# A change to a kernel

A Trainium2 kernel in raw Bass. Each change is traced through the code before it is run; then its result is given, and at the end why.

## The inputs

From the reference program:

~~~python
D_MODEL = 1024
BATCH = 1
SEQ = 256
DEPTH = 4
N_MIXERS = 3
HEAD_DIM = 64
RMS_EPS = 1e-6
NSA_HEADS = 16
NSA_GROUPS = 4
NSA_REP = NSA_HEADS // NSA_GROUPS
NSA_KV = NSA_GROUPS * HEAD_DIM
CMP_BLOCK = 32
CMP_STRIDE = 16
CMP_HIDDEN = 256
SLC_BLOCK = 64
SLC_TOPK = 16
WINDOW = 512
WIN_QBLOCK = 128
NSA_Q_CHUNK = 64
NSA_IN = NSA_HEADS * HEAD_DIM + 6 * NSA_KV + 3 * NSA_HEADS
NSA_SPLITS = [NSA_HEADS * HEAD_DIM + i * NSA_KV for i in range(7)]
MOBA_HEADS = 16
MOBA_BLOCK = 256
MOBA_TOPK = 3
MOBA_Q_CHUNK = 32
CONV_WIDTH = 3
D_FF = -(-8 * D_MODEL // (3 * 256)) * 256
DEPTH_2 = 2
GRID_W = 64
CTX_LEN = 256
Q_BLOCK = 128
ROPE_THETA = 10000.0
LN_EPS = 1e-5
D_FF_2 = 4 * D_MODEL
MLA_HEADS = 8
MLA_Q_RANK = 512
MLA_KV_RANK = 256
MLA_NOPE = 128
MLA_ROPE = 64
MLA_V = 128
NA_HEADS = 16
NA_HEAD_DIM = D_MODEL // NA_HEADS
NA_WIN_ROWS = 8
NA_WIN_COLS = 16
GQA_HEAD_DIM = 128
GQA_Q_HEADS = D_MODEL // GQA_HEAD_DIM
GQA_KV_HEADS = GQA_Q_HEADS // 4
def setup_inputs(seed=0):
    out = dict(first_inputs(seed))
    for name, value in second_inputs(seed + 1).items():
        if name != "x":
            out[name + "_2"] = value
    return out
def setup_inputs(seed=0):
    import zlib
    import numpy as np
    out = dict(_drawn_inputs(seed))
    spreads = {}
    factors = {'norm_final': 3.011,
     'nsa_cmp_pos_k': 6.396,
     'mla_q_norm_2': 8.0,
     'mla_kv_norm_2': 8.0,
     'na_b_qkv_2': 8.0,
     'na_rpb_2': 8.0}
    for name, (base, spread) in spreads.items():
        noise = np.random.default_rng([zlib.crc32(name.encode()), seed]).standard_normal(out[name].shape)
        drawn = base * np.exp(spread * noise) if base else spread * noise
        out[name] = __import__('jax').numpy.asarray(drawn.astype(out[name].dtype))
    for name, factor in factors.items():
        out[name] = (out[name] * factor).astype(out[name].dtype)
    return out
~~~

## The kernel

This version passes the check below. Parts that the changes do not touch are left out, as marked.

~~~python
from contextlib import ExitStack
import concourse.bass as bass
from concourse import mybir
from concourse.alu_op_type import AluOpType as ALU
import numpy as np
ACT = mybir.ActivationFunctionType
F32 = mybir.dt.float32
F32R = mybir.dt.float32r
AX_X = mybir.AxisListType.X
P = 128
D = 1024
S = 256
KD = D // P
# ... lines 14 to 16 left out
CMP_BLOCK, CMP_STRIDE, CMP_HIDDEN = 32, 16, 256
N_CMP = (S - CMP_BLOCK) // CMP_STRIDE + 1
CS = 16
D_FF = -(-8 * D // (3 * 256)) * 256
FT = D_FF // P
MLA_H, NOPE, ROPE, MLA_V, Q_RANK, KV_RANK = 8, 128, 64, 128, 512, 256
QR, KR = Q_RANK // P, KV_RANK // P
GRID_W = 64
# ... lines 25 to 29 left out
ADA_CHUNKS = 6
MOD_TILES = 2 * ADA_CHUNKS * KD
MOD_LAST = MOD_TILES - KD
LAT = slice(S, 2 * S)
# ... lines 34 to 54 left out
ADA_GATE = range(2, FT - 3, 2)
ADA_DOWN = (1, 3, 5)
ADA_AT = {"ffn": [*ADA_GATE] + [FT + 2 * k + 1 for k in ADA_DOWN], "moba": (2, 4, 6), "nsa": (0,)}
ADA_EARLY = 4 * len(ADA_AT["ffn"]) + len(ADA_AT["moba"]) + len(ADA_AT["nsa"])
ADA_MLP = [[0, 0, 0, 1, 2, 2, 2, 2] + [1, 1, 1, 1, 2, 2, 2, 2] * 2 + [1, 1, 1] + [0] * 5,
           [0, 0, 0, 0, 1, 1, 1, 1] * 2 + [0] * 16]
def _stream():
    units = [(stage, arg, j) for stage, arg in PROGRAM for j in range(len(WIDTHS[stage]))]
    stream, ada = [("weights", n) for n in range(SLOTS)], 0
    for u in range(U):
        if u + SLOTS < U:
            stream.append(("weights", u + SLOTS))
        if u + 1 < U:
            stage, arg, j = units[u + 1]
            many = int((stage, arg) != ("nsa", 0) and j in ADA_AT.get(stage, ()))
            if stage == "mlp":
                many = ADA_MLP[arg][j]
            for _ in range(many):
                stream.append(("ada", ada))
                ada += 1
    return stream, ada
STREAM, ADA_UNITS = _stream()
STREAM_WIDTHS = [UNIT_WIDTHS[n] if kind == "weights" else D for kind, n in STREAM]
assert ADA_UNITS == MOD_TILES
# ... lines 79 to 93 stand in the diff
    def next(self, name):
        self.n[name] += 1
        return self.n[name] - 1
def halves(width):
    cut = -(-width // (2 * P)) * P
    return slice(0, cut), slice(cut, width)
def program(nc, weights, small, x_t, c_rows, ctx_t, na_bias, na_bv, out_t):
    with ExitStack() as ctx:
        def sem(name):
            return ctx.enter_context(nc.semaphore(name))
        def sb(name, shape, dt=F32):
            return ctx.enter_context(nc.sbuf_tensor(name, shape, dt))
        w_hi = sb("w_hi", [P, SLOTS, UC], F32R)
        w_lo_at = nc.sbuf_base
        w_lo = sb("w_lo", [P, SLOTS, UC], F32R)
        w_raw = nc.alloc_sbuf_tensor_at("w_raw", [P, SLOTS, UC], F32, offset=w_lo_at)
        X = sb("X", [P, KD, 2 * S])
        a_both = sb("a_both", [P, 2, KD, 2 * S], F32R)
        a_hi, a_lo = a_both[:, 0], a_both[:, 1]
        hid_both = sb("hid_both", [P, 2, FT * S], F32R)
        hid_hi, hid_lo = hid_both[:, 0], hid_both[:, 1]
        hid_f32 = [nc.alloc_sbuf_tensor_at(f"hid_f32_{j}", [P, FT * S], F32, offset=nc.sbuf_base - (2 - j) * FT * S * 4)
                   for j in range(2)]
# ... lines 117 to 125 left out
        sm = sb("sm", [P, N_SMALL])
        mod = sb("mod", [P, MOD_TILES, 2])
        gate = sb("gate", [P, 2, 3 * HEADS])
        k_cmp = sb("k_cmp", [P, 2, 2 * CS])
# ... lines 130 to 133 left out
        alpha_g, alpha_b = sb("alpha_g", [P, KD]), sb("alpha_b", [P, KD])
        spare = sb("spare", [P, 1])
        stat = sb("stat", [P, S // P])
        r_row = sb("r_row", [P, S])
        ln_stat = sb("ln_stat", [P, 3, 4])
        low_stat = sb("low_stat", [P, 2, 4])
        cmp_max = sb("cmp_max", [P, 2 * HEADS])
        cmp_sum = sb("cmp_sum", [P, 2 * HEADS])
        q_sb, k_sb = qk[:, 0:KD], qk[:, KD:2 * KD]
        sq_sum = p_ring[:, 0, 0:S]
        ln_sum, ln_sq = p_ring[:, 2, :], p_ring[:, 1, :]
        y_acc = q_sb
        k_hi, k_lo = qk_r[:, 0:KD], qk_r[:, KD:2 * KD]
        ps = ctx.enter_context(nc.psum_tensor("ps", [P, 8, 512], F32))
        BANK = {"A": 0, "D": 2, "E": 4}
        products = ps[:, 5:7, :].rearrange("p a (b n) -> p (a b) n", n=S)
        STAT, T0, O0 = 7, 3, 5
        MLA_S = (0, 1, 2, 7)
        PAIR_S, PAIR_T, PAIR_O = ((0, 1), (6, 7)), (4, 5), (2, 3)
        CMP_BANK = 7
        CMP_SUM = (5, 6)
        MEAN, TOK, SPREAD = 4, 5, 6
        STREAM_BANKS = [(4, 5, 5), (7, 6, 6)]
# ... lines 157 to 163 stand in the diff
        mid_ready = sem("mid_ready")
        taken = {r: sem(f"taken_{r}") for r in "ADE"}
        c_loaded, c_late_loaded, ada_landed = sem("c_loaded"), sem("c_late_loaded"), [sem("ada_landed0"), sem("ada_landed1")]
        ada_sum, c_late_ready = sem("ada_sum"), sem("c_late_ready")
        res_sq, res_acc, sum_done = sem("res_sq"), sem("res_acc"), sem("sum_done")
        std_ready = sem("std_ready")
        ln = {e: sem(f"ln_{e}") for e in ("pair", "shift", "squared", "added", "summed", "mean", "totals", "var", "std",
                                          "recip", "spread")}
        recip_ready, spread_done = sem("recip_ready"), sem("spread_done")
        centered, x_norm = sem("centered"), sem("x_norm")
        normed, norm_hi, operand = sem("normed"), sem("norm_hi"), sem("operand")
        hid_f, hid_h, hid_ready = sem("hid_f"), sem("hid_h"), sem("hid_ready")
        low_copied, gate_scaled, silu_done = sem("low_copied"), sem("gate_scaled"), sem("silu_done")
        dve_step, act_step = sem("dve_step"), sem("act_step")
        att = {n: {e: sem(f"{n}_{e}") for e in ("s_ready", "s_taken", "exp_done", "p_ready", "t_ready",
                                                "t_taken", "pv_done", "o_hi", "o_ready")}
               for n in ("nsa0", "nsa1", "moba0", "mla0", "na0")}
        nsa = [{e: sem(f"{e}{j}") for e in ("shifted", "blocks", "blocks_hi", "blocks_ready", "gelu", "gelu_t", "gelu_ready", "cmp_scores",
                                            "cmp_shifted", "cmp_exp", "cmp_p", "cmp_t", "cmp_t_taken")}
               for j in range(2)]
        conv_hi, conv_ready = sem("conv_hi"), sem("conv_ready")
        ctx_loaded, rope_ready, mods_ready = sem("ctx_loaded"), sem("rope_ready"), sem("mods_ready")
        low = {e: sem(f"low_{e}") for e in ("squared", "totals", "std", "recip", "spread")}
        low_high = {e: sem(f"low_high_{e}") for e in "qk"}
        low_split = {e: sem(f"low_split_{e}") for e in "qk"}
        bias_loaded = [sem(f"bias_loaded{i}") for i in range(4)]
        bv_loaded, stored, x_final = sem("bv_loaded"), sem("stored"), sem("x_final")
# ... lines 191 to 219 left out
        def causal_pair(tile, q_tile, k_tile, v_of, first, last, gate_at=None, cmp=None):
# ... lines 221 to 227 left out
            return dict(tile=tile, first=first, last=last, heads=heads, gate=gate_at,
                        rows=[(slice(0, P), col("causal", P, P)), (slice(P, 3 * P), col("causal", 0, 2 * P))],
# ... lines 230 to 248 left out
        def mla_items():
            items = []
            for p in range(MLA_H // 2):
                for part in range(3):
                    for h in (2 * p, 2 * p + 1):
# ... lines 254 to 260 left out
                        none = col("zero")
# ... lines 262 to 303 left out
        NB = 2 * 16 * GROUPS * CS
        blk_hi, blk_lo = hid_hi[:, 0:NB], hid_lo[:, 0:NB]
        kg_hi = hid_hi[:, NB:NB + 2 * GROUPS * CS]
        kg_lo = hid_lo[:, NB:NB + 2 * GROUPS * CS]
        G0 = NB + 2 * GROUPS * CS
# ... lines 309 to 311 left out
        gel = k_sb[0:GROUPS * CS, 4, 0:2 * CMP_HIDDEN]
        GEL_BANK = 4
        c_act = [X[:, KD // 2 * j:KD // 2 * (j + 1), CTX] for j in range(2)]
# ... lines 315 to 328 left out
        conv_z, conv_out = (v_sb[:, 2 * h:2 * h + 2, :].rearrange("p a (b t) -> p (a b) t", b=4) for h in range(2))
        gate_up_slot = [p_ring[:, j, :].rearrange("p (a t) -> p a t", a=2) for j in range(2)]
        low_slot, down_low = p_ring[:, 2, :].rearrange("p (a t) -> p a t", a=2), p_ring[:, 0, S:2 * S]
        down_slot = [p_ring[:, 1, S * h:S * h + S] for h in range(2)]
        norm_slot = [p_ring[:, 2, S * h:S * h + S] for h in range(2)]
        turn_slot = [p_ring[:, 0, S * h:S * h + S] for h in range(2)]
        def mods(layer, chunk, k, s):
            j = (layer * ADA_CHUNKS + chunk) * KD + k
            return mod[:, j, s:s + 1]
        block = ctx.enter_context(nc.Block())
        @block.sync
        def _(sp):
            def load(at):
                kind, n = STREAM[at]
                width = STREAM_WIDTHS[at]
                src = weights[:, at * UC:at * UC + width]
                if kind == "ada":
                    wait(sp, ada_sum, 4 + 2 * (n - 1))
                    if n == ADA_EARLY:
                        sp.wait_ge(att["mla0"]["o_ready"], MLA_H)
                    if n == MOD_LAST:
                        sp.wait_ge(att["na0"]["s_taken"], len(ITEMS["na0"]))
                    sp.dma_start(ada_w[:, n % 2, 0:width], src).then_inc(ada_landed[n % 2], 16)
# ... lines 352 to 359 stand in the diff
                tiles = slice(2 * h, 2 * h + 2)
                sp.wait_ge(x_final, tiles.stop)
                sp.dma_start(out[:, tiles, :], X[:, tiles, LAT]).then_inc(stored, 16)
            sp.wait_ge(stored, 64)
        @block.tensor
        def _(pe):
            cnt = Counts()
            n = dict(tile=0, hid=0, ln=0, chain=0, squares=0, res=0, recip=0, unit=None, fresh=None)
            def mm(out, stationary, moving, start, stop):
                return nc.tensor.matmul(out, stationary, moving, start=start, stop=stop)
            def begin(u):
                wait(pe, lo_split, 2 * u + 1)
                n["unit"] = u
            def weights_at(c):
                u = n["unit"]
                if u is not None and c.stop > halves(UNIT_WIDTHS[u])[0].stop:
                    wait(pe, lo_split, 2 * u + 2)
                    n["unit"] = None
            def wide_tile(out, high, low, xh, both, start, stop):
                if not stop:
                    mm(out, high, both, start, False)
                last = mm(out[:, S:2 * S], low, xh, False, False)
                if stop:
# ... lines 383 to 444 left out
            def residual_sums():
                n["res"] += KD
                pe.wait_ge(res_acc, n["res"])
                for j in range(S // P):
                    last = mm(ps[:, STAT, j:j + 1], sq_sum[:, j * P:(j + 1) * P], ones[:, 0:1], True, True)
                last.then_inc(sum_done, 1)
            def residual_spread():
                n["recip"] += 1
                pe.wait_ge(recip_ready, n["recip"])
                for j in range(S // P):
                    last = mm(ps[:, STAT, j * P:(j + 1) * P], stat[:, j:j + 1].to_broadcast([P, P]), ident, True, True)
# ... lines 456 to 479 left out
            def shift_mean(T):
                pe.wait_ge(ln["pair"], n["ln"] + 1)
                mm(ps[:, STAT, 0:T], ones, ln_sum[:, 0:T], True, True).then_inc(ln["shift"], 1)
            def layer_mean(c, bank):
                n["chain"] += 1
                pe.wait_ge(ln["summed"], n["chain"])
                mm(ps[:, bank, 0:c.stop - c.start], ones, ln_sum[:, c], True, True).then_inc(ln["mean"], 1)
            def layer_totals(c, tok_bank, many):
                n["squares"] += many
                tokens = range((c.stop - c.start) // P)
                for j in tokens:
                    at = c.start + j * P
                    mm(ps[:, tok_bank, j:j + 1], ln_sum[:, at:at + P], ones[:, 0:1], True, True)
                pe.wait_ge(ln["added"], n["squares"])
                for j in tokens:
                    at = c.start + j * P
                    last = mm(ps[:, tok_bank, 4 + j:5 + j], ln_sq[:, at:at + P], ones[:, 0:1], True, True)
                last.then_inc(ln["totals"], 1)
            def layer_spread(first, many, bank, at):
                pe.wait_ge(ln["recip"], n["chain"])
                for j in range(many):
                    last = mm(ps[:, bank, at + j * P:at + (j + 1) * P], ln_stat[:, 2, first + j:first + j + 1].to_broadcast([P, P]),
                              ident, True, True)
# ... lines 503 to 533 left out
            def attention(name):
                a, items = att[name], ITEMS[name]
                for i in range(len(items) + 3):
# ... lines 537 to 550 left out
                    if 0 <= i - 2 < len(items):
# ... lines 552 to 555 left out
                        for to, frm in items[b]["turns"]:
                            last = nc.tensor.transpose(ps[:, T0 + b % 2, to:to + P], p_slot[b % 4][:, frm:frm + P], ident)
# ... lines 558 to 569 left out
            def pair_attention(name, src, beside):
# ... lines 571 to 573 left out
                def out_part(tiles):
# ... lines 575 to 579 left out
                    for k in tiles:
# ... lines 581 to 586 left out
                for i in range(N + 3):
# ... lines 588 to 599 left out
                    if 0 <= b < N:
                        pe.wait_ge(a["p_ready"], b + 1)
                        for e in range(2):
                            if b >= 1:
                                pe.wait_ge(a["t_taken"], 2 * b - 1 + e)
                            for to, frm in items[b]["turns"]:
                                last = nc.tensor.transpose(ps[:, PAIR_T[e], to:to + P], p_pair(name, b)[:, e * W + frm:e * W + frm + P],
                                                           ident)
# ... lines 608 to 626 left out
            WIDE = 4 * GROUPS * CS
            def wide(x, i):
                return x[:, i * GROUPS * CS:(i + 1) * GROUPS * CS].unsqueeze(1).to_broadcast([P, 4, GROUPS * CS])
            def raw_tokens(tt):
                return [(a_hi[:, k, tt * P:tt * P + P], a_lo[:, k, tt * P:tt * P + P]) for k in range(KD)]
            def run_nsa(j):
# ... lines 633 to 640 left out
                N = GROUPS * CS
# ... lines 642 to 662 left out
                for kv in range(2):
                    for m in range(2):
                        c = kv * CMP_HIDDEN + m * P
                        last = nc.tensor.transpose(ps[:, GEL_BANK, (2 * kv + m) * N:(2 * kv + m + 1) * N], gel[:, c:c + P],
                                                   ident[0:N, 0:N])
# ... lines 668 to 687 left out
                for b in range(2):
                    for t in range(2 * REP):
                        c = (b * 2 * REP + t) * 2 * CS
                        last = mm(ps[:, CMP_BANK, c:c + 2 * CS], q_sb[:, t, b * P:(b + 1) * P], k_cmp[:, t // REP, :], True, True)
# ... lines 692 to 699 left out
                def beside(i):
# ... lines 701 to 703 left out
                    if i == 1:
                        pe.wait_ge(nsa[j]["cmp_p"], 1)
                        for g in range(GROUPS):
                            for b in range(2):
                                at = 2 * g + b
                                last = nc.tensor.transpose(ps[:, PAIR_T[at // 4], at % 4 * P:at % 4 * P + P],
                                                           p_cmp[:, (b * HEADS + g * REP) * 32:(b * HEADS + g * REP) * 32 + P], ident)
# ... lines 711 to 808 left out
            def low_sums(i):
                pe.wait_ge(taken["DE"[i]], cnt.n["DE"[i]])
                for j in range(4):
                    last = mm(ps[:, LOW_TOK, 4 * i + j:4 * i + j + 1], low_sq[i][:, j * P:(j + 1) * P], ones[:, 0:1], True, True)
                last.then_inc(low["totals"], 1)
            def low_spread(i):
                pe.wait_ge(low["recip"], i + 1)
                for j in range(4):
                    last = mm(ps[:, LOW_SPREAD, j * P:(j + 1) * P], low_stat[:, i, j:j + 1].to_broadcast([P, P]), ident, True, True)
# ... lines 818 to 890 left out
            pe.wait_ge(small_loaded, 16)
# ... lines 892 to 895 left out
        def _(act):
# ... lines 897 to 901 left out
            def split(u):
                wait(act, landed[u % SLOTS], 16 * (u // SLOTS + 1))
                for c in halves(UNIT_WIDTHS[u]):
                    nc.scalar.copy(w_hi[:, u % SLOTS, c], raw(u, c)).then_inc(hi_split, 1)
# ... lines 906 to 910 left out
            def ahead(u):
                if u + 2 < U:
                    split(u + 2)
# ... lines 914 to 927 left out
            def raw_tile(k, gain):
                r = cnt.next("res")
                if gain is not None:
                    n["tile"] += 1
                    nc.scalar.activation(a_hi[:, k, CTX], X[:, k, LAT], ACT.Copy, scale=gain[:, k:k + 1]).then_inc(norm_hi, 1)
                wait(act, res_acc, r - 1)
                nc.scalar.activation(t_ring[:, r % 2, 0:S], X[:, k, LAT], ACT.Square).then_inc(res_sq, 1)
            def residual_tile(made, k, gain, ring="D"):
                wait(act, taken[ring], made[1] + 1)
                raw_tile(k, gain)
            def ready_sqrt():
                act.wait_ge(act_step, n["step"])
                step(nc.scalar.activation(spare[:, :], col("ones", 0, 1), ACT.Sqrt))
            def residual_deviation():
                n["sum"] += 1
                act.wait_ge(sum_done, n["sum"])
                nc.scalar.activation(stat[:, 0:S // P], ps[:, STAT, 0:S // P], ACT.Sqrt, bias=col("rms_eps"), scale=1.0 / D
                                     ).then_inc(std_ready, 1)
            def mixer_ends(gain, first="D"):
                for i in range(4):
# ... lines 948 to 951 left out
                    for m in range(2):
                        residual_tile(made[m], 2 * i + m, gain, ring)
                    ahead(u)
                residual_deviation()
            def layer_units(cols, T, layer, then=None, first="D"):
# ... lines 957 to 961 left out
                for i in range(4):
# ... lines 963 to 967 left out
                    for k in [[], [0, 1, 2, 3], [4, 5], [6, 7]][i]:
# ... lines 969 to 973 left out
                        nc.scalar.activation(t_ring[:, k % 2, 0:T], X[:, k, cols], ACT.Square).then_inc(ln["squared"], 1)
                act.wait_ge(ln["var"], n["chain"])
                nc.scalar.activation(ln_stat[:, 1, 0:T // P], ln_stat[:, 0, 0:T // P], ACT.Sqrt, bias=col("ln_eps")
# ... lines 977 to 980 left out
                if not then:
                    for k in range(KD):
                        act.wait_ge(x_norm, x0 + k + 1)
                        nc.scalar.activation(X[:, k, cols], X[:, k, cols], ACT.Identity, bias=col("ln2_b", layer * KD + k),
                                             scale=col("ln2_g", layer * KD + k)).then_inc(x_final, 1)
                    return
                for k in range(KD):
# ... lines 988 to 990 left out
                    nc.scalar.activation(t, X[:, k, cols], ACT.Identity, bias=mod_b[:, k, 0:1], scale=mod_g[:, k, 0:1]).then_inc(normed, 1)
                    high_tile(a_hi[:, k, cols], t)
            def stream_layer():
# ... lines 994 to 997 left out
                def square(i, k, c):
                    wait(act, ln["added"], r0 + i - 1)
                    nc.scalar.activation(t_ring[:, i % 2, c], X[:, k, c], ACT.Square).then_inc(ln["squared"], 1)
# ... lines 1001 to 1003 left out
                def deviation(s_):
                    n["chain"] += 1
                    act.wait_ge(ln["var"], n["chain"])
                    nc.scalar.activation(ln_stat[:, 1, 2 * s_:2 * s_ + 2], ln_stat[:, 0, 2 * s_:2 * s_ + 2], ACT.Sqrt, bias=col("ln_eps")
                                         ).then_inc(ln["std"], 1)
                def modulated(k, c, side):
# ... lines 1010 to 1013 left out
                    nc.scalar.activation(t, X[:, k, c], ACT.Identity, bias=mod_b[:, k, side:side + 1], scale=mod_g[:, k, side:side + 1]
# ... lines 1015 to 1027 left out
                split(units[1] + 1)
# ... lines 1029 to 1031 left out
                split(units[1] + 2)
                for i, q in enumerate(made[4:8]):
                    part_square(8 + i, q)
                    if i == 1:
                        split(units[1] + 3)
# ... lines 1037 to 1072 left out
                                                            accum_out=sums[:, i % 4, x:x + 1])
                        last.then_inc(a["exp_done"], 1)
                        if load_bias and i + 2 < N:
                            load_bias(i + 2)
                    if beside:
                        beside(i)
                    b = i - 1
                    if 0 <= b < N:
                        for e in range(2):
                            act.wait_ge(a["t_ready"], 2 * b + e + 1)
                            if b >= PAIR_SLOTS:
                                act.wait_ge(a["pv_done"], b - PAIR_SLOTS + 1)
                            nc.scalar.copy(t_pair(name, b)[:, e * W:(e + 1) * W], ps[:, PAIR_T[e], 0:W]).then_inc(a["t_taken"], 1)
                    b = i - 3
                    if 0 <= b and items[b]["last"]:
                        act.wait_ge(a["pv_done"], b + 1)
                        t = items[b]["tile"]
                        nc.scalar.copy(a_hi[:, t, LAT], ps[:, PAIR_O[t % 2], 0:S]).then_inc(a["o_hi"], 1)
            def skip(rings, times=1):
                for _ in range(times):
                    u, _ = next_unit(rings)
                    ahead(u)
            def run_nsa(j):
                s = nsa[j]
# ... lines 1097 to 1108 stand in the diff
                        act.dma_start(c_act[h], c_rows[:, h].rearrange("p (a b) -> p a b", b=S)).then_inc(c_loaded, 16)
                skip("AA", 2)
                act.wait_ge(taken["A"], cnt.n["A"])
                q_spare = q_sb[:, :, S:2 * S].rearrange("p (a e) t -> p a e t", e=2)
                for e in range(2):
                    for to in range(2):
                        act.dma_start(q_spare[half(to), :, e, :],
                                      k_sb[half(e), 4:6, :].rearrange("p a (b t) -> p (a b) t", b=2)).then_inc(s["shifted"], 16)
                skip("AA", 4)
                def blocks_high(kv):
                    c = slice(kv * NB // 2, (kv + 1) * NB // 2)
                    act.wait_ge(s["blocks"], 4 * kv + 4)
                    nc.scalar.copy(blk_hi[:, c], blk_f[:, c]).then_inc(s["blocks_hi"], 1)
                def gelu(kv, u):
                    act.wait_ge(unit_done, u + 1)
                    nc.scalar.activation(gel[:, kv * CMP_HIDDEN:(kv + 1) * CMP_HIDDEN], ps[0:GROUPS * CS, CMP_SUM[kv], 0:CMP_HIDDEN],
                                         ACT.Gelu_apprx_tanh).then_inc(s["gelu"], 1)
                blocks_high(0)
                skip("AA")
                skip("")
                blocks_high(1)
                skip("AA")
                skip("")
                gelu(0, cnt.n["unit"] - 1)
# ... lines 1133 to 1144 left out
                for e in range(2):
                    for pair in range(2):
                        g = 2 * pair + e
                        ins = nc.scalar.copy(k_cmp[half(e), pair, e * CS:(e + 1) * CS], ps[half(e), bank, g * CS:(g + 1) * CS])
# ... lines 1149 to 1172 left out
                mixer_ends(col("norm_ffn", 3 * j * KD, KD), "A")
            def run_moba(_):
# ... lines 1175 to 1177 left out
                mixer_ends(col("norm_ffn", KD, KD), "A")
            def run_conv(_):
# ... lines 1180 to 1186 left out
                mixer_ends(col("norm_ffn", 2 * KD, KD))
            def run_ffn(i):
                h0 = cnt.n["hid"]
                gain = col("norm_mix", (i + 1) * KD, KD) if i < 3 else None
# ... lines 1191 to 1209 left out
                def down(k):
# ... lines 1211 to 1217 left out
                    residual_tile(made, k, gain)
# ... lines 1219 to 1235 left out
            def run_enter(_):
                split(cnt.n["unit"] + 2)
                for k in range(KD):
# ... lines 1239 to 1241 left out
                    nc.scalar.activation(norm_slot[k % 2], X[:, k, LAT], ACT.Identity, bias=mods(0, 0, k, 0), scale=mods(0, 1, k, 0)
                                         ).then_inc(normed, 1)
                    high_tile(a_hi[:, k, LAT], norm_slot[k % 2])
            def run_mla(_):
# ... lines 1246 to 1248 left out
                def low_tiles(made, ring, dst, gain):
                    for m in range(2):
# ... lines 1251 to 1253 left out
                        nc.scalar.activation(dst[:, m, :], ps[:, bank, :], ACT.Copy, scale=gain[:, m:m + 1]).then_inc(norm_hi, 1)
# ... lines 1255 to 1260 left out
                def low_deviation(i):
                    act.wait_ge(low["totals"], i + 1)
                    nc.scalar.activation(low_stat[:, i, :], ps[:, LOW_TOK, 4 * i:4 * i + 4], ACT.Sqrt, bias=col("rms_eps"),
# ... lines 1264 to 1329 left out
            def run_na(_):
                scaled = sm[:, SMALL["na_bq"]]
                step(nc.scalar.mul(scaled, scaled, HD ** -0.5))
                act.wait_ge(operand, n["tile"])
                act.dma_start(p_ring[:, 0:2, :].rearrange("p a b -> p (a b)"), na_bv).then_inc(bv_loaded, 16)
                act.wait_ge(act_step, n["step"])
                for i in range(4):
                    ring = "DAEA"[i]
                    u, made = next_unit(2 * ring)
                    for m in range(2):
                        drain(k_sb[:, 2 * i + m, :], made[m], func=ACT.Identity, ring=ring, bias=col("na_bk", 2 * i + m))
                    if i > 0:
                        ahead(u)
                for i in range(4):
                    u, made = next_unit("AA")
                    for m in range(2):
                        drain(q_sb[:, 2 * i + m, LAT], made[m], func=ACT.Identity, scale=HD ** -0.5, bias=col("na_bq", 2 * i + m))
                    ahead(u)
                def load_bias(i):
                    for e in range(2):
                        slot = 2 * (i % 2) + e
                        act.dma_start(bias_ring[:, slot, S:2 * S], na_bias[i // 2 * 2 + e, i % 2]).then_inc(bias_loaded[slot], 16)
                for i in range(2):
                    load_bias(i)
# ... lines 1354 to 1360 stand in the diff
                run[stage_name](arg)
        @block.vector
        def _(dve):
            cnt = Counts()
            n = dict(std=0, spread=0, tile=0, ln=0, chain=0, squares=0, step=0, norm=0, low=0, low_part=0)
            v = nc.vector
            def step(ins):
                ins.then_inc(dve_step, 1)
                n["step"] += 1
            def sync():
                dve.wait_ge(dve_step, n["step"])
            def minus(out, a, b):
                return v.tensor_tensor(out, a, b.bitcast(F32), ALU.subtract)
            def split(u):
                for j, c in enumerate(halves(UNIT_WIDTHS[u])):
                    wait(dve, hi_split, 2 * u + j + 1)
                    minus(w_lo[:, u % SLOTS, c], raw(u, c), w_hi[:, u % SLOTS, c]).then_inc(lo_split, 1)
            def ahead(u):
                if u + 2 < U:
                    split(u + 2)
            def next_unit(rings):
                return unit(cnt, rings)
            def skip(rings, times=1):
                for _ in range(times):
# ... lines 1385 to 1410 left out
            def raw_low(k, gain):
                if gain is None:
                    return
                n["tile"] += 1
                dve.wait_ge(norm_hi, n["tile"])
                v.scalar_tensor_tensor(a_lo[:, k, CTX], X[:, k, LAT], gain[:, k:k + 1], a_hi[:, k, CTX].bitcast(F32),
                                       ALU.mult, ALU.subtract).then_inc(operand, 1)
# ... lines 1418 to 1425 left out
            def finish_mods(j0, j1):
                step(v.tensor_tensor(mod[:, j0:j1, :], mod[:, j0:j1, :], col("ada_b", j0, j1 - j0).unsqueeze(2).to_broadcast([P, j1 - j0, 2]),
# ... lines 1428 to 1445 left out
            def scale_residual(k, cols):
                step(v.tensor_scalar(X[:, k, cols], X[:, k, cols], alpha_g[:, k:k + 1], alpha_b[:, k:k + 1], ALU.mult, ALU.add))
# ... lines 1448 to 1457 left out
            def layer_begins(res, cols, T, r0, first="D"):
                total = ln_sum[:, 0:T]
                def residual(k, m, ring="D"):
                    bank = ready(m)
                    for c, s_ in HALVES if cols == ALL else [(LAT, 0)]:
                        src = ps[:, bank, c] if cols == ALL else ps[:, bank, 0:S]
                        last = v.scalar_tensor_tensor(X[:, k, c], src, mods(*res, k, s_), X[:, k, c], ALU.mult, ALU.add)
                    last.then_inc(taken[ring], 1)
                def shifted(k):
                    return v.scalar_tensor_tensor(X[:, k, cols], ps[:, STAT, 0:T], -1.0 / (2 * P), X[:, k, cols], ALU.mult, ALU.add)
# ... lines 1468 to 1471 left out
                v.tensor_tensor(total, X[:, 0, cols], X[:, 1, cols], ALU.add).then_inc(ln["pair"], 1)
# ... lines 1473 to 1485 left out
                step(v.tensor_tensor(total, X[:, 2, cols], X[:, 3, cols], ALU.add))
# ... lines 1487 to 1504 left out
            def layer_units(res, cols, T, then=None, first="D"):
# ... lines 1506 to 1511 left out
                for i in range(2, 4):
# ... lines 1513 to 1517 left out
                    for m in range(2):
# ... lines 1519 to 1521 left out
                        ins = v.tensor_tensor(total, total, X[:, k + m, cols], ALU.add)
# ... lines 1523 to 1530 left out
                def center(k):
                    return v.scalar_tensor_tensor(X[:, k, cols], ps[:, MEAN, 0:T], -1.0 / D, X[:, k, cols], ALU.mult, ALU.add)
# ... lines 1533 to 1541 left out
                for k in range(KD + 1):
                    if k < KD:
# ... lines 1544 to 1547 left out
                        v.tensor_tensor(X[:, k, cols], X[:, k, cols], ps[:, SPREAD, 0:T], ALU.mult).then_inc(x_norm, 1)
# ... lines 1549 to 1562 left out
            def stream_layer(res):
# ... lines 1564 to 1573 left out
                def arrives(q):
                    wait(dve, *q["ready"])
                    x = X[:, q["k"], q["c"]]
                    v.scalar_tensor_tensor(x, ps[:, q["bank"], 0:S], mods(*res, q["k"], int(q["c"] == CTX)), x, ALU.mult, ALU.add
                                           ).then_inc(taken[q["ring"]], 1)
                def counted(i, q):
# ... lines 1580 to 1582 left out
                    ins = v.tensor_tensor(total, total, X[:, q["k"], q["c"]], ALU.add)
# ... lines 1584 to 1588 left out
                def center(k, s_):
                    x = X[:, k, (CTX, LAT)[s_]]
                    step(v.scalar_tensor_tensor(x, ps[:, STREAM_BANKS[s_][0], 0:S], -1.0 / D, x, ALU.mult, ALU.add))
                def normalized(k, s_):
                    x = X[:, k, (CTX, LAT)[s_]]
# ... lines 1594 to 1644 left out
            def add_square():
                r = cnt.next("res")
                wait(dve, res_sq, r + 1)
                wait(dve, res_acc, r)
                v.tensor_tensor(sq_sum, sq_sum, t_ring[:, r % 2, 0:S], ALU.add).then_inc(res_acc, 1)
            def mixer_ends(gain, first="D"):
                step(v.memset(sq_sum, 0.0))
                sync()
                for i in range(4):
                    ring = first if i == 0 else "D"
                    u, made = next_unit(2 * ring)
                    for m in range(2):
                        bank = ready(made[m])
                        k = 2 * i + m
                        v.tensor_tensor(X[:, k, LAT], ps[:, bank, 0:S], X[:, k, LAT], ALU.add).then_inc(taken[ring], 1)
                    for m in range(2):
                        raw_low(2 * i + m, gain)
                        add_square()
                    ahead(u)
            def pair_attention(name, beside=None, bias=False):
                a, items = att[name], ITEMS[name]
                N, W = len(items), WIDTH[name]
                tiles = 0
                for i in range(N + 4):
# ... lines 1669 to 1704 left out
                    if 0 <= b and items[b]["last"]:
                        tiles += 1
                        dve.wait_ge(a["o_hi"], tiles)
                        t = items[b]["tile"]
                        minus(a_lo[:, t, LAT], ps[:, PAIR_O[t % 2], 0:S], a_hi[:, t, LAT]).then_inc(a["o_ready"], 1)
            def attention(name):
                a, items = att[name], ITEMS[name]
                tiles = 0
                for i in range(len(items) + 4):
# ... lines 1714 to 1727 left out
                        for r, (c, _) in enumerate(items[b]["rows"]):
                            last = v.tensor_scalar(p_slot[b % 4][:, c], p_slot[b % 4][:, c], recip[:, b % 4, r:r + 1], None, ALU.mult)
                        last.then_inc(a["p_ready"], 1)
                    b = i - 4
                    if 0 <= b and items[b]["last"]:
                        tiles += 1
                        dve.wait_ge(a["o_hi"], tiles)
                        t = items[b]["tile"]
                        minus(a_lo[:, t, :], ps[:, O0 + t % 2, :], a_hi[:, t, :]).then_inc(a["o_ready"], 1)
            def values(rings, unit_col, width, add=None):
                u, made = next_unit(rings)
                for tt, m in enumerate(made):
                    bank = ready(m)
                    dst = v_sb[:, tt, unit_col:unit_col + width]
                    if add is None:
                        ins = v.tensor_scalar(dst, ps[:, bank, 0:width], stat[:, tt:tt + 1], None, ALU.mult)
                    else:
                        ins = v.tensor_tensor(dst, ps[:, bank, 0:width], add, ALU.add)
                    ins.then_inc(taken["D"], 1)
                ahead(u)
            def run_nsa(j):
                s = nsa[j]
                if cnt.n["unit"] == 0:
# ... lines 1751 to 1764 stand in the diff
                    if j == 1 and n_unit in ADA_AT["nsa"]:
                        ada_tile()
                for kv in range(2):
                    ahead(scaled_unit(lambda pair: k_sb[:, 4 + kv, pair * S:(pair + 1) * S]))
                    besides(kv)
                v_rep = [h.rearrange("p (m g r c) -> p m g r c", m=2, g=GROUPS, r=REP) for h in (vg_hi, vg_lo)]
                step(v.memset(vg_hi.bitcast(F32), 0.0))
                step(v.memset(vg_lo.bitcast(F32), 0.0))
                step(v.memset(p_cmp, 0.0))
                blocks = blk_f.rearrange("p (kv l g c) -> p kv l g c", kv=2, l=16, g=GROUPS)
                step(v.memset(blk_f.rearrange("p (n c) -> p n c", c=CS)[:, :, N_CMP:CS], 0.0))
                def add_positions(kv, par, late):
                    src = q_sb[half(par), kv * GROUPS:(kv + 1) * GROUPS, S:2 * S].rearrange("p g (c o) -> p g c o", o=CMP_STRIDE)
                    pos = sm[half(par), SMALL["pos"].start + (j * 2 + kv) * 16:SMALL["pos"].start + (j * 2 + kv) * 16 + 16]
                    for g in range(GROUPS):
                        at = src[:, g, late:late + N_CMP, par:CMP_STRIDE:2].rearrange("p c l -> p l c")
                        ps_ = pos[:, late * 8:late * 8 + 8].unsqueeze(2).to_broadcast([HD, 8, N_CMP])
                        ins = v.tensor_tensor(blocks[half(par), kv, late * 8:late * 8 + 8, g, 0:N_CMP], at, ps_, ALU.add)
                    ins.then_inc(s["blocks"], 1)
                parts8 = [(kv, par, late) for kv in range(2) for par in range(2) for late in range(2)]
                def query(i):
                    ahead(scaled_unit(lambda m: q_sb[:, 2 * i + m, 0:S]))
                    besides(2 + i)
# ... lines 1788 to 1821 left out
                N = GROUPS * CS
# ... lines 1823 to 1825 left out
                rep = [ps[:, GEL_BANK, (2 + m) * N:(3 + m) * N].rearrange("p (g c) -> p g c", g=GROUPS).unsqueeze(2)
                       .to_broadcast([P, GROUPS, REP, CS]) for m in range(2)]
                for m in range(2):
                    step(v.tensor_copy(v_rep[0][:, m, :, :, 0:CS], rep[m]))
                sync()
                minus(kg_lo, k_gel, kg_hi).then_inc(s["gelu_ready"], 1)
                for m in range(2):
                    ins = minus(v_rep[1][:, m, :, :, 0:CS], rep[m], v_rep[0][:, m, :, :, 0:CS])
# ... lines 1834 to 1842 left out
                rows3 = cmp_s.rearrange("p (n c) -> p n c", c=CS)
                for b in range(2):
                    mask = sm[:, SMALL["cmp_mask"].start + b * CS:SMALL["cmp_mask"].start + (b + 1) * CS]
                    mask = mask.unsqueeze(1).unsqueeze(1).to_broadcast([P, 2, REP, CS])
# ... lines 1847 to 1854 left out
                v.tensor_tensor(rows3, rows3, cmp_max[:, :].unsqueeze(2).to_broadcast([P, 2 * HEADS, CS]), ALU.subtract
                                ).then_inc(s["cmp_shifted"], 1)
                u, _ = next_unit("DD")
                def beside(i):
# ... lines 1859 to 1867 left out
                    for b in range(2):
                        c = slice(b * HEADS, (b + 1) * HEADS)
                        step(v.scalar_tensor_tensor(cmp_sum[:, c], cmp_sum[:, c], col("valid", b), gate[:, b, 0:HEADS],
                                                    ALU.mult, ALU.mult))
                    sync()
                    v.tensor_tensor(p_cmp.rearrange("p (n c) -> p n c", c=32)[:, :, 0:CS], rows3,
                                    cmp_sum[:, :].unsqueeze(2).to_broadcast([P, 2 * HEADS, CS]), ALU.mult).then_inc(s["cmp_p"], 1)
                pair_attention(f"nsa{j}", beside)
                mixer_ends(col("norm_ffn", 3 * j * KD, KD), "A")
            def run_moba(_):
# ... lines 1878 to 1885 left out
                mixer_ends(col("norm_ffn", KD, KD), "A")
            def run_conv(_):
# ... lines 1888 to 1891 left out
                def product(k):
# ... lines 1893 to 1900 left out
                    w = [col("conv_w", j * KD + k) for j in range(3)]
# ... lines 1902 to 1927 left out
                mixer_ends(col("norm_ffn", 2 * KD, KD))
            def run_ffn(i):
# ... lines 1930 to 1935 left out
                gain = col("norm_mix", (i + 1) * KD, KD) if i < 3 else None
# ... lines 1937 to 1962 left out
                def down(k):
# ... lines 1964 to 1967 left out
                    x, total = X[:, k, LAT], down_slot[k % 2]
# ... lines 1969 to 1976 left out
                    raw_low(k, gain)
                    add_square()
# ... lines 1979 to 1988 left out
            def run_enter(_):
                norm_row()
                split(cnt.n["unit"] + 2)
                for k in range(KD + 1):
                    if k < KD:
                        v.scalar_tensor_tensor(X[:, k, LAT], X[:, k, LAT], col("norm_final", k), r_row[:, :], ALU.mult, ALU.mult
# ... lines 1995 to 2005 left out
                for k in range(KD):
                    step(v.tensor_scalar(X[:, k, LAT], X[:, k, LAT], ALPHA, None, ALU.mult))
                    step(v.tensor_scalar(X[:, k, CTX], ctx_raw[:, k, :], ALPHA, None, ALU.mult))
# ... lines 2009 to 2017 left out
            def run_mla(_):
                def low_tiles(i, made, ring, hi, lo, gain):
                    for m in range(2):
# ... lines 2021 to 2025 left out
                        v.scalar_tensor_tensor(lo[:, m, :], ps[:, bank, :], gain[:, m:m + 1], hi[:, m, :].bitcast(F32),
# ... lines 2027 to 2111 left out
            def run_mlp(i):
# ... lines 2113 to 2157 left out
                if i == 1:
                    dve.wait_ge(ada_sum, 2 * MOD_TILES + 4)
                    finish_mods(MOD_LAST, MOD_TILES)
                    sync()
                for q in range(4):
                    up(q)
                    for k in (2 * q, 2 * q + 1):
                        for c, s_ in HALVES if i == 0 else [(LAT, 0)]:
                            y = y_acc[:, k, c] if i == 0 else y_acc[:, k, 0:S]
                            step(v.scalar_tensor_tensor(X[:, k, c], y, mods(i, 5, k, s_), X[:, k, c], ALU.mult, ALU.add))
# ... lines 2168 to 2196 left out
            dve.wait_ge(small_loaded, 16)
# ... lines 2198 to 2272 left out
def _ada_units(i):
    return np.concatenate([np.asarray(i["ada_w_2"][layer]).T for layer in range(2)]).reshape(MOD_TILES, P, D)
# ... lines 2275 to 2277 left out
def _small(i):
    s = np.zeros((P, N_SMALL), np.float32)
    def put(name, a):
        s[:, SMALL[name]] = a
    for name, key in [("norm_mix", "norm_mix"), ("norm_ffn", "norm_ffn"), ("norm_final", "norm_final"), ("ada_b", "ada_b_2"),
                      ("ln1_g", "ln1_g_2"), ("ln1_b", "ln1_b_2"), ("ln2_g", "ln2_g_2"), ("ln2_b", "ln2_b_2"),
                      ("q_norm", "mla_q_norm_2"), ("kv_norm", "mla_kv_norm_2"), ("conv_w", "conv_w")]:
        put(name, _features(i[key]))
    b = np.asarray(i["na_b_qkv_2"][0])
    put("na_bq", _features(b[0:D]))
    put("na_bk", _features(b[D:2 * D]))
    pos = np.stack([i["nsa_cmp_pos_k"], i["nsa_cmp_pos_v"]], axis=1)
    put("pos", pos.reshape(2, 2, CMP_BLOCK // 2, 2 * HD).transpose(3, 0, 1, 2).reshape(P, -1))
    put("rms_eps", RMS_EPS)
    put("ln_eps", LN_EPS)
    q = np.arange(P)[:, None] + P * np.arange(2)[None, :]
    put("valid", q >= CMP_BLOCK - 1)
    c = np.arange(CS)
    seen = (c * CMP_STRIDE + CMP_BLOCK - 1 <= q[:, :, None]) & (c < N_CMP)
    put("cmp_mask", np.where(seen, 0.0, NEG).reshape(P, -1))
    p = np.arange(P)
    put("causal", np.concatenate([np.zeros((P, P)), np.where(p[None, :] <= p[:, None], 0.0, NEG)], axis=1))
    put("ident", np.eye(P))
    put("ones", 1.0)
    d = p % ROPE
    t = np.arange(S)
    pos = np.where((d < ROPE // 2)[:, None], t // GRID_W, t % GRID_W).astype(np.float32)
    n = ROPE // 4
    freqs = np.power(np.float32(ROPE_THETA), -(np.arange(n, dtype=np.float32) / np.float32(n))).astype(np.float32)
    ang = pos * freqs[d % n][:, None]
# ... lines 2308 to 2320 left out
def kernel(**inputs):
# ... lines 2322 to 2325 left out
    weights = np.zeros((P, len(STREAM), UC), np.float32)
    for at, (kind, _) in enumerate(STREAM):
# ... lines 2328 to 2330 left out
    arrays = {
        "weights": weights.reshape(P, len(STREAM) * UC),
        "small": _small(i),
        "x_t": np.ascontiguousarray(i["x"][0].T),
# ... lines 2335 to 2345 left out
~~~

## The check

Each version is built for the chip and then run in the instruction-level simulator with its race detector on. The run must end, and the outputs must be finite and agree with the reference within bounds. A version can fail by a data race, a semaphore race, a deadlock, NaN or inf, wrong values, a read of memory that it has not written, or a refusal by the build. The simulator fills memory that was never written with NaN and refuses most reads of bytes that still belong to an earlier tile. The race detector takes semaphore waits and drains, with what follows from them, as order. Queue order serves between TensorE's matmuls and transposes, except in the row-tile case below; on another engine it does not order a compute instruction's write after an earlier compute instruction's read, whatever the distance. It also counts as data races, when nothing orders them, two engines on one PSUM bank and 32-partition quadrant, reads included; two matmuls from different row tiles of one tiling mode into one bank and quadrant; and two Pool instructions in which different Q7 cores both read or both write the same 16 partitions, the cores being counted from each operand's start partition. A wait on an engine's compute instruction covers its earlier compute instructions. Most reads of SBUF or PSUM bytes last written under another tensor's name are refused, padding included.

## Change 1, to the kernel above

~~~diff
--- before.py
+++ after.py
@@ -79,15 +79,17 @@
 SMALL = {}
 _at = 0
 for _name, _width in [
-    ("norm_mix", 4 * KD), ("norm_ffn", 4 * KD), ("norm_final", KD), ("ada_b", MOD_TILES),
+    ("norm_mix", 4 * KD), ("rms_eps", 1), ("ident", P), ("ones", P), ("norm_ffn", 4 * KD), ("norm_final", KD), ("ada_b", MOD_TILES),
     ("ln1_g", 2 * KD), ("ln1_b", 2 * KD), ("ln2_g", 2 * KD), ("ln2_b", 2 * KD), ("q_norm", QR), ("kv_norm", KR),
-    ("na_bq", KD), ("na_bk", KD), ("conv_w", 3 * KD), ("pos", 2 * 2 * CMP_BLOCK // 2), ("rms_eps", 1), ("ln_eps", 1),
-    ("zero", 1), ("valid", 2), ("cmp_mask", 2 * CS), ("causal", 2 * P), ("ident", P), ("ones", P),
+    ("na_bq", KD), ("na_bk", KD), ("conv_w", 3 * KD), ("pos", 2 * 2 * CMP_BLOCK // 2), ("ln_eps", 1),
+    ("zero", 1), ("valid", 2), ("cmp_mask", 2 * CS), ("causal", 2 * P),
     ("cos", S), ("sin", S),
 ]:
     SMALL[_name] = slice(_at, _at + _width)
     _at += _width
 N_SMALL = _at
+FIRST_SMALL = slice(0, SMALL["ones"].stop)
+REST_SMALL = slice(SMALL["ones"].stop, N_SMALL)
 class Counts:
     def __init__(self):
         self.n = {"unit": 0, "ada": 0, "A": 0, "D": 0, "E": 0, "mid": 0, "hid": 0, "relu": 0, "res": 0}
@@ -157,7 +159,7 @@
         def col(name, i=0, n=1):
             return sm[:, SMALL[name].start + i:SMALL[name].start + i + n]
         ident, ones = col("ident", 0, P), col("ones", 0, P)
-        small_loaded, x_loaded = sem("small_loaded"), sem("x_loaded")
+        small_loaded, rest_loaded, x_loaded = sem("small_loaded"), sem("rest_loaded"), [sem("x_loaded0"), sem("x_loaded1")]
         landed = [sem(f"landed{i}") for i in range(SLOTS)]
         hi_split, lo_split = sem("hi_split"), sem("lo_split")
         unit_done = sem("unit_done")
@@ -352,8 +354,12 @@
                 else:
                     wait(sp, unit_done, n - SLOTS + 1)
                     sp.dma_start(raw(n, slice(0, width)), src).then_inc(landed[n % SLOTS], 16)
-            sp.dma_start(X[:, :, LAT], x_t.rearrange("(k p) t -> p k t", p=P)).then_inc(x_loaded, 16)
-            for at in range(len(STREAM)):
+            load(0)
+            x_rows = x_t.rearrange("(k p) t -> p k t", p=P)
+            for h in range(2):
+                tiles = slice(KD // 2 * h, KD // 2 * (h + 1))
+                sp.dma_start(X[:, tiles, LAT], x_rows[:, tiles]).then_inc(x_loaded[h], 16)
+            for at in range(1, len(STREAM)):
                 load(at)
             out = out_t.rearrange("(k p) t -> p k t", p=P)
             for h in range(4):
@@ -1097,12 +1103,13 @@
                 if cnt.n["unit"] == 0:
                     gain = col("norm_mix", 0, KD)
                     ready_sqrt()
-                    act.wait_ge(x_loaded, 16)
-                    for k in range(KD // 2):
+                    split(0)
+                    act.dma_start(sm[:, REST_SMALL], small[:, REST_SMALL]).then_inc(rest_loaded, 16)
+                    for k in range(KD):
+                        if k % (KD // 2) == 0:
+                            act.wait_ge(x_loaded[2 * k // KD], 16)
                         raw_tile(k, gain)
-                    split(0)
-                    for k in range(KD // 2, KD):
-                        raw_tile(k, gain)
+                    act.wait_ge(rest_loaded, 16)
                     split(1)
                     residual_deviation()
                     for h in range(2):
@@ -1354,7 +1361,7 @@
                 skip("DDDD", 4)
                 pair_attention("na0", load_bias=load_bias)
                 layer_units(LAT, S, 1, True, "A")
-            act.dma_start(sm[:, :], small).then_inc(small_loaded, 16)
+            act.dma_start(sm[:, FIRST_SMALL], small[:, FIRST_SMALL]).then_inc(small_loaded, 16)
             act.wait_ge(small_loaded, 16)
             run = dict(nsa=run_nsa, ffn=run_ffn, moba=run_moba, conv=run_conv, enter=run_enter, mla=run_mla, mlp=run_mlp, na=run_na)
             for stage_name, arg in PROGRAM:
@@ -1751,14 +1758,13 @@
                     gain = col("norm_mix", 0, KD)
                     step(v.memset(sq_sum, 0.0))
                     sync()
-                    dve.wait_ge(x_loaded, 16)
-                    for k in range(KD // 2):
+                    split(0)
+                    for k in range(KD):
+                        if k % (KD // 2) == 0:
+                            dve.wait_ge(x_loaded[2 * k // KD], 16)
                         raw_low(k, gain)
                         add_square()
-                    split(0)
-                    for k in range(KD // 2, KD):
-                        raw_low(k, gain)
-                        add_square()
+                    dve.wait_ge(rest_loaded, 16)
                     split(1)
                 norm_row()
                 def besides(n_unit):
~~~

### Trace

Step 1. The hunks in order.
- SMALL: `rms_eps`, `ident`, `ones` move up behind `norm_mix`. `FIRST_SMALL` and `REST_SMALL` are new.
- Semaphores: `rest_loaded` is new, and `x_loaded` becomes a list of two.
- Sync queue: `load(0)` goes first, then X in two DMAs of four tiles, then `load(1)` onward.
- Scalar, first nsa: `split(0)` moves ahead of the tiles, a DMA of `sm[:, REST_SMALL]` is issued, X is awaited by halves, and `rest_loaded` is awaited before `split(1)`.
- Scalar start: the `small_loaded` DMA now covers only `FIRST_SMALL`.
- Vector, first nsa: `split(0)` moves ahead, X is awaited by halves, and `rest_loaded` is awaited before `split(1)`.

Step 2. Column arithmetic. `norm_mix` takes 0 to 31, `rms_eps` 32, `ident` 33 to 160, `ones` 161 to 288. So FIRST is 0:289 and REST is 289:N_SMALL, and the two DMAs cover every column once. The set of names and widths is unchanged, so `N_SMALL` and the size of `sm` are unchanged. `_small` writes through `s[:, SMALL[name]]`, and reads go through `SMALL` as well, so host and device move together.

Is the new start of `ident` legal? It starts at byte 132, a multiple of 4; the Trainium skill (SBUF) asks an operand to start at a multiple of its element size, which fp32 at 132 meets. `ones` starts at byte 644, also a multiple of 4.

Step 3. Which engine reads REST columns before they land? Three engines had been covered by the one `small_loaded` wait.
- Tensor: `pe.wait_ge(small_loaded, 16)`. Its printed reads of `sm` are `ident` and `ones`, in transposes, sums and spreads. Both lie below column 289, so `small_loaded` covers them.
- Scalar: before `act.wait_ge(rest_loaded, 16)` it runs `ready_sqrt` (`col("ones", 0, 1)`), `split(0)`, which reads no `sm`, and eight `raw_tile` calls with `gain = col("norm_mix", 0, KD)`. All are in FIRST. `residual_deviation` reads `rms_eps`, column 32, after both waits.
- Vector: before `dve.wait_ge(rest_loaded, 16)` it runs the memset of `sq_sum`, `split(0)`, and eight `raw_low` and `add_square` pairs. Only `norm_mix` is read.

Every later vector or scalar read, such as `norm_ffn` in `mixer_ends`, `pos` in `add_positions`, `cmp_mask`, or `ada_b` in `finish_mods`, follows that engine's own wait on `rest_loaded` in program order. The scalar write of `na_bq` in `run_na` also follows it.

Step 4. Does the REST DMA collide with concurrent reads of `sm`? While it is in flight, readers use `norm_mix` and `ones`, within bytes 0 to 1155 of each partition, while the DMA writes from byte 1156. The bytes are disjoint. Two DMAs of one queue are not ordered by that queue (the Trainium skill, DMA), but these destinations do not overlap, and each has its own semaphore that reaches exactly 16.

Step 5. The X halves. `tiles` is 0:4 for h=0 and 4:8 for h=1, source and destination both [128, 4, 256]. Each increments its own `x_loaded[h]` by 16, so no completion of one half can fill the count of the other.

The loop index: `k % 4 == 0` holds at k=0 and k=4. `2 * k // KD` is (2*0)//8 = 0 and (2*4)//8 = 1. Hence tiles 0 to 3 follow half 0 and tiles 4 to 7 follow half 1, on scalar and vector alike. Later readers on those engines have passed both waits. The scalar queue's `c_act` DMA writes the CTX columns, other bytes than LAT. Whether an unprinted line still uses `x_loaded` as a single semaphore cannot be read here.

Step 6. Sync order. `STREAM[0]` is `("weights", 0)`, so `load(0)` takes the else branch; its `unit_done` threshold is 1 - SLOTS, which is at most 0 and asks for nothing. It increments `landed[0]` by 16. The loop then starts at 1, so no unit is loaded twice and none is missed; `at * UC` is unchanged. The X DMAs carry no wait and cannot be blocked.

Step 7. Can moving `split(0)` deadlock? Scalar waits `landed[0]` >= 16, supplied by the first sync DMA, which depends on nothing. It then makes `hi_split` 1 and 2. Vector's `split(0)` waits 1 and 2 and makes `lo_split` 1 and 2. Its in-place read of `raw(0, c)` is after the DMA through scalar's wait on `landed[0]` and the `hi_split` increment.

Vector's memset of `sq_sum` still precedes the first add with its `sync()`. Counts used by the tensor engine, `lo_split` 1 and 2 for unit 0 and 3 and 4 for unit 1, keep their order.

Step 8. The tile loop, by hand.
- r=0: scalar writes `a_hi` tile 0 (`norm_hi` 1), waits `res_acc` >= -1, writes `t_ring[0]`, `res_sq` 1. Vector waits `norm_hi` 1, then `res_sq` 1 and `res_acc` 0, and makes `res_acc` 1.
- r=4: scalar waits `x_loaded[1]`, then `res_acc` >= 3, so the previous reader of slot 0 (r=2) is done. Vector waits `res_sq` 5 and `res_acc` 4.
- r=7: scalar waits `res_acc` >= 6, vector makes `res_acc` 8, which `residual_sums` needs.

Removing the middle `split(0)` removed no wait these steps use. Vector reaches `rest_loaded` and `split(1)` only after `res_acc` 8, and needs `hi_split` 3 and 4. Scalar gets there after its tile 7, which needs only `res_acc` 6. There is no cycle.

Step 9. Does anything wait on scalar while it waits for `rest_loaded`? Its own queue issued that DMA before the loop, without a wait, so completion is independent of any engine's later progress. The wait is finite.

Step 10. Weighing. Splitting the load of `sm` is the riskiest point, since the tensor engine never waits for `rest_loaded`; it is closed by `ident` and `ones` ending at `FIRST_SMALL`'s stop, and by the two `rest_loaded` waits for scalar and vector. The semaphores are separate per DMA, and the moved splits form no cycle. No fault was found on the printed lines, so the forecast is that the version passes; the remaining doubt is lines left out that may read `sm` or `x_loaded`.

Verdict before the run: it passes the check (chance of passing: 92 in 100).

### Result

The version passed the check. It also gave the right result on a Trainium2 chip.

## Why change 1 passed

A near version failed with a semaphore race:

~~~text
SemaphoreRace: Activation (I-16887) waits for semaphore $101 x_loaded >= 16, which can be met by SP (I-59) (incremented it to 16) and also by SP (I-60) (incremented it to 32): on hardware the wait may pass after either.
~~~

From that version to this one:

~~~diff
--- before.py
+++ after.py
@@ -160,5 +160,5 @@
             return sm[:, SMALL[name].start + i:SMALL[name].start + i + n]
         ident, ones = col("ident", 0, P), col("ones", 0, P)
-        small_loaded, x_loaded = sem("small_loaded"), sem("x_loaded")
+        small_loaded, rest_loaded, x_loaded = sem("small_loaded"), sem("rest_loaded"), [sem("x_loaded0"), sem("x_loaded1")]
         landed = [sem(f"landed{i}") for i in range(SLOTS)]
         hi_split, lo_split = sem("hi_split"), sem("lo_split")
@@ -359,5 +359,5 @@
             for h in range(2):
                 tiles = slice(KD // 2 * h, KD // 2 * (h + 1))
-                sp.dma_start(X[:, tiles, LAT], x_rows[:, tiles]).then_inc(x_loaded, 16)
+                sp.dma_start(X[:, tiles, LAT], x_rows[:, tiles]).then_inc(x_loaded[h], 16)
             for at in range(1, len(STREAM)):
                 load(at)
@@ -1105,10 +1105,10 @@
                     ready_sqrt()
                     split(0)
-                    act.dma_start(sm[:, REST_SMALL], small[:, REST_SMALL]).then_inc(small_loaded, 16)
+                    act.dma_start(sm[:, REST_SMALL], small[:, REST_SMALL]).then_inc(rest_loaded, 16)
                     for k in range(KD):
                         if k % (KD // 2) == 0:
-                            act.wait_ge(x_loaded, 16 * (2 * k // KD + 1))
+                            act.wait_ge(x_loaded[2 * k // KD], 16)
                         raw_tile(k, gain)
-                    act.wait_ge(small_loaded, 32)
+                    act.wait_ge(rest_loaded, 16)
                     split(1)
                     residual_deviation()
@@ -1762,8 +1762,8 @@
                     for k in range(KD):
                         if k % (KD // 2) == 0:
-                            dve.wait_ge(x_loaded, 16 * (2 * k // KD + 1))
+                            dve.wait_ge(x_loaded[2 * k // KD], 16)
                         raw_low(k, gain)
                         add_square()
-                    dve.wait_ge(small_loaded, 32)
+                    dve.wait_ge(rest_loaded, 16)
                     split(1)
                 norm_row()
~~~

The easiest place to break was the split of the X load into two DMAs in flight together. `.then_inc(x_loaded[h], 16)` and `wait_ge(x_loaded[2 * k // KD], 16)` keep it right: each semaphore has one producer, so 16 can only mean that the awaited half has landed.

The near version used one `x_loaded` for both halves. Its message names the Activation wait `>= 16`, which SP I-59 (to 16) and SP I-60 (to 32) can both meet. The rule is in the message, and the Trainium skill's DMA page gives the cause: each DMA's engines post their increments independently, so with two DMAs on one semaphore the later one's early increments can fill the count while part of the first has not landed. `raw_tile(0, gain)` could then read old bytes of X.

The near version also shared `small_loaded` (16, then 32). There the scalar engine issues the second DMA after its own `act.wait_ge(small_loaded, 16)`, so the second DMA's increment is ordered after those that each wait for 16 counts, and this sharing is safe; the message does not name that pair and it was not run on its own.

The other risk, REST columns read too early, is closed by `rest_loaded` on scalar and vector. The printed tensor reads, `ident` and `ones`, end at column 288, inside `FIRST_SMALL`.

The trace in hindsight. Step 5 decided it: "no completion of one half can fill the count of the other" is the very point on which the near version fails. The recounts hold: columns 0:289, REST from byte 1156, `res_acc` at least 3 before r=4 and 6 before r=7, `hi_split` 3 and 4 for unit 1. Step 5's doubt about unprinted uses of `x_loaded`, and the same doubt about unprinted reads of `sm`, rested on left-out lines; the simulator pass settles them for the check, and the chip run gave the right result. Step 6 took the left-out helper `wait` to ask nothing at a threshold of at most 0; the run ended, which fits.

To carry over. When one load is cut into several DMAs that are in flight together, check that each one awaited before the rest has its own semaphore; on a shared one, a threshold below the total does not tell which DMA landed. When a constants table is loaded in parts, check for each engine that its reads before the later wait lie in the first part.
